# A change to a kernel

A Trainium2 kernel in Tile. Each change is traced through the code before it is run; then its result is given, and at the end why.

## The inputs

From the reference program:

~~~python
D_MODEL = 1024
BATCH = 1
SEQ = 1024
DEPTH = 2
DEC_BATCH = 1
DEC_SEQ = 64
PAST_LEN = 128
CHUNK = 64
N_A = DEPTH // 2
N_B = DEPTH - N_A
RMS_EPS = 1e-5
RW_HEAD = 64
RW_HEADS = D_MODEL // RW_HEAD
D_DECAY_LORA = 64
D_AAA_LORA = 64
D_GATE_LORA = 160
LNX_EPS = 64e-5
HEAD_DIM = 64
N_Q_HEADS = D_MODEL // HEAD_DIM
N_KV_HEADS = 4
GROUP = N_Q_HEADS // N_KV_HEADS
WINDOW = 128
WIN_CHUNKS = WINDOW // CHUNK
ROT_DIM = HEAD_DIM // 4
ROPE_THETA = 500000.0
ATTN_SCALE = 1.0 / math.sqrt(HEAD_DIM)
NEG_INF = -1e30
D_FF = ((8 * D_MODEL // 3 + 255) // 256) * 256
kernel_name = "yoco_rwkv7_swa_sink_stream_step"
_drawn_inputs = setup_inputs
def setup_inputs(seed: int = 0) -> dict:
    key = jax.random.key(seed)
    ks = iter(jax.random.split(key, 48))
    nrm = lambda shape, scale: jax.random.normal(next(ks), shape, jnp.float32) * scale
    gain = lambda shape: 1.0 + nrm(shape, 0.02)
    D = D_MODEL
    KVW = N_KV_HEADS * HEAD_DIM
    QW = N_Q_HEADS * HEAD_DIM
    return {
        "x_prompt": nrm((BATCH, SEQ, D), 1.0),
        "x_sample": nrm((DEC_BATCH, DEC_SEQ, D), 1.0),
        "state_wkv": nrm((N_A, DEC_BATCH, RW_HEADS, RW_HEAD, RW_HEAD), 0.5),
        "state_shift": nrm((N_A, DEC_BATCH, D), 1.0),
        "cache_k": nrm((DEC_BATCH, WINDOW, N_KV_HEADS, HEAD_DIM), 1.0),
        "cache_v": nrm((DEC_BATCH, WINDOW, N_KV_HEADS, HEAD_DIM), 1.0),
        "norm_mix": gain((DEPTH, D)),
        "norm_ffn": gain((DEPTH, D)),
        "rw_mu": jax.random.uniform(next(ks), (N_A, 6, D), jnp.float32),
        "rw_w_rkv": nrm((N_A, 3, D, D), D ** -0.5),
        "rw_w0": -1.5 + nrm((N_A, D), 1.0),
        "rw_w1": nrm((N_A, D, D_DECAY_LORA), D ** -0.5),
        "rw_w2": nrm((N_A, D_DECAY_LORA, D), 0.1 * D_DECAY_LORA ** -0.5),
        "rw_a0": nrm((N_A, D), 0.1),
        "rw_a1": nrm((N_A, D, D_AAA_LORA), D ** -0.5),
        "rw_a2": nrm((N_A, D_AAA_LORA, D), 0.5 * D_AAA_LORA ** -0.5),
        "rw_g1": nrm((N_A, D, D_GATE_LORA), D ** -0.5),
        "rw_g2": nrm((N_A, D_GATE_LORA, D), D_GATE_LORA ** -0.5),
        "rw_k_k": 0.85 + nrm((N_A, D), 0.02),
        "rw_k_a": gain((N_A, D)),
        "rw_r_k": nrm((N_A, RW_HEADS, RW_HEAD), 0.1),
        "rw_lnx_w": gain((N_A, D)),
        "rw_lnx_b": nrm((N_A, D), 0.02),
        "rw_w_o": nrm((N_A, D, D), D ** -0.5),
        "kv_norm": gain((D,)),
        "w_kv": nrm((D, 2 * KVW), D ** -0.5),
        "b_kv": nrm((2 * KVW,), 0.02),
        "w_q": nrm((N_B, D, QW), D ** -0.5),
        "b_q": nrm((N_B, QW), 0.02),
        "attn_sinks": nrm((N_B, N_KV_HEADS, GROUP), 1.0),
        "w_o": nrm((N_B, QW, D), QW ** -0.5),
        "b_o": nrm((N_B, D), 0.02),
        "ffn_w_in": nrm((DEPTH, D, 2 * D_FF), D ** -0.5),
        "ffn_w_out": nrm((DEPTH, D_FF, D), D_FF ** -0.5),
        "norm_final": gain((D,)),
    }
def setup_inputs(seed=0):
    import zlib
    import numpy as np
    out = dict(_drawn_inputs(seed))
    spreads = {}
    factors = {'norm_ffn': 2.966,
     'rw_w1': 6.173,
     'rw_w2': 5.738,
     'rw_k_k': 30.844,
     'rw_lnx_w': 4.653,
     'rw_lnx_b': 4.156,
     'kv_norm': 8.184,
     'b_kv': 8.128,
     'b_q': 8.0,
     'attn_sinks': 64.0,
     'b_o': 16.154,
     'norm_final': 23.221}
    for name, (base, spread) in spreads.items():
        noise = np.random.default_rng([zlib.crc32(name.encode()), seed]).standard_normal(out[name].shape)
        drawn = base * np.exp(spread * noise) if base else spread * noise
        out[name] = __import__('jax').numpy.asarray(drawn.astype(out[name].dtype))
    for name, factor in factors.items():
        out[name] = (out[name] * factor).astype(out[name].dtype)
    return out
~~~

## The kernel

This version passes the check below. Parts that the changes do not touch are left out, as marked.

~~~python
import math
from collections import deque, namedtuple
from contextlib import ExitStack
import concourse.bass as bass
import concourse.tile as tile
from concourse import mybir
from concourse._compat import with_exitstack
F32 = mybir.dt.float32
F32R = mybir.dt.float32r
AF = mybir.ActivationFunctionType
ALU = mybir.AluOpType
AX = mybir.AxisListType
PSUM = bass.MemoryType.PSUM
DRAM = bass.MemoryType.DRAM
EM05 = math.exp(-0.5)
LNX_EPS = 64e-5
def bc(ap, n):
    return ap.unsqueeze(len(ap.shape)).broadcast_to(list(ap.shape) + [n])
def mid(ap, n):
    return ap.unsqueeze(1).broadcast_to([ap.shape[0], n] + list(ap.shape[1:]))
class Two:
    def __init__(self, tc):
        self.tc, self.pe = tc, 0
    def at(self, pe, rest):
        self.pe, self.tc.cur_priority = int(pe * 1000000), int(rest * 1000000)
    def __enter__(self):
        self.rest, self.tc.cur_priority = self.tc.cur_priority, self.pe
    def __exit__(self, *a):
        self.pe, self.tc.cur_priority = self.tc.cur_priority, self.rest
        return False
class Rwkv:
    def __init__(self, tc, sb, ps, cst, scr):
        self.tc, self.nc, self.sb, self.ps, self.c, self.scr = tc, tc.nc, sb, ps, cst, scr
        self.n = 0
        self.two = Two(tc)
    def t(self, shape, tag, bufs=1, dt=F32):
        self.n += 1
        return self.sb.tile(shape, dt, name=f"r_{tag}_{self.n}", tag=tag, bufs=bufs)
    def p(self, shape, tag, bufs):
        self.n += 1
        return self.ps.tile(shape, F32, name=f"p_{tag}_{self.n}", tag=tag, bufs=bufs)
    def pp(self):
        return self.p([128, 512], "rp", 2)
    def pc(self):
        return self.p([128, 512], "rc", 2)
    def mm(self, *a, **k):
        with self.two:
            self.nc.tensor.matmul(*a, **k)
    def tr(self, *a):
        with self.two:
            self.nc.tensor.transpose(*a)
    def tmp(self, n=64):
        return self.t([128, 8, 65], "rt", 3)[:, :, :n]
    def start(self):
        nc = self.nc
        self.W = self.sb.tile([128, 8, 64], F32, name="W", tag="W", bufs=1)
        nc.gpsimd.memset(self.W, 0.0)
    def prep(self, ch):
        nc, c = self.nc, self.c
        V, S, G = nc.vector, nc.scalar, nc.gpsimd
        r = self.t([128, 8, 64], "r_r")
        k = self.t([128, 8, 64], "r_k")
        a = self.t([128, 8, 64], "r_a")
        s = self.t([128, 8, 64], "r_s", 2)
        flat = lambda x: x.rearrange("p a b -> p (a b)")
        for x, n in ((s, "s"), (k, "k"), (a, "a"), (r, "r")):
            nc.sync.dma_start(flat(x), self.scr[n][ch])
        kkr, sq = self.tmp(), self.tmp()
        G.tensor_tensor(out=kkr, in0=k, in1=bc(c["k_k"], 64), op=ALU.mult)
        S.activation(sq, kkr, AF.Square)
        pn = self.pp()[0:64, 0:16].rearrange("p (par j) -> p par j", par=2)
        for j in range(8):
            self.mm(pn[:, :, j], lhsT=sq[:, j, :], rhs=c["bd"][:, 0:128:64], start=True, stop=True)
        n4 = self.t([128, 32], "n4")
        for q in range(4):
# ... lines 76 to 78 left out
        V.reciprocal(out=n4, in_=n4)
        nl = self.t([128, 32], "nl", 3)
        V.transpose(out=nl, in_=n4)
        IP, P = s, self.tmp(65)
# ... lines 83 to 85 left out
        S.activation(IP, s, AF.Exp, scale=-1.0)
        PC = self.t([128, 8], "PC", 3)
        V.tensor_copy(PC, P[:, :, 63])
        AR = self.t([128, 8, 2, 64], "AR", 3)
        BK = self.t([128, 8, 2, 64], "BK")
        V.tensor_tensor(out=AR[:, :, 1, :], in0=r, in1=P, op=ALU.mult)
        kp = self.t([128, 8, 64], "rkr")
        V.scalar_tensor_tensor(out=kp, in0=a, scalar=-1.0, in1=bc(c["k_a"], 64), op0=ALU.add, op1=ALU.mult)
        V.scalar_tensor_tensor(out=kp, in0=kp, scalar=1.0, in1=k, op0=ALU.add, op1=ALU.mult)
        V.tensor_tensor(out=BK[:, :, 1, :], in0=kp, in1=IP, op=ALU.mult)
        V.tensor_tensor(out=a, in0=a, in1=kkr, op=ALU.mult)
        V.tensor_tensor(out=BK[:, :, 0, :], in0=a, in1=IP, op=ALU.mult)
        V.scalar_tensor_tensor(out=AR[:, :, 0, :], in0=kkr, scalar=-1.0, in1=Pex, op0=ALU.mult, op1=ALU.mult)
        G.tensor_tensor(out=kp, in0=kp, in1=r, op=ALU.mult)
        G.tensor_tensor(out=kp, in0=kp, in1=bc(c["r_k"], 64), op=ALU.mult)
        X = self.t([128, 16, 128], "G", 2)
        flat2 = lambda x: x.rearrange("p a b -> p (a b)")
        for g in range(2):
            ps = [self.pp().rearrange("p (a b) -> p a b", a=4) for _ in range(2)]
            for i in range(4):
                for par in range(2):
                    h = slice(64 * par, 64 * par + 64)
                    self.mm(ps[par][:, i, :], lhsT=flat2(BK[h, 4 * g + i]), rhs=flat2(AR[h, 4 * g + i]), start=True, stop=True)
            for par in range(2):
                V.tensor_tensor(out=X[:, 8 * par + 4 * g:8 * par + 4 * g + 4, :], in0=ps[par], in1=mid(c["mask"], 4), op=ALU.mult)
        vf = self.t([128, 8, 64], "vf", 3)
        nc.sync.dma_start(flat(vf), self.scr["v"][ch])
        pb = self.pp()
        self.mm(pb, lhsT=c["bd"], rhs=flat(kp), start=True, stop=True)
        V.tensor_tensor(out=flat(vf), in0=pb, in1=flat(vf), op=ALU.mult)
        return dict(AR=AR, BK=BK, X=X, PC=PC, vf=vf, nl=nl)
    def prep2(self, d):
        nc = self.nc
        V, S = nc.vector, nc.scalar
        AR, X = d["AR"], d["X"]
        d["W"] = self.inverse(X, d["nl"])
        Xh = X.rearrange("p (par j) t -> p j par t", par=2)
        V.tensor_copy(Xh[0:64, :, 0, 0:64], AR[0:64, :, 0, :])
        S.copy(Xh[0:64, :, 1, 0:64], AR[64:128, :, 0, :])
        flat2 = lambda x: x.rearrange("p a b -> p (a b)")
        BT = d["BT"] = self.t([128, 16, 64], "BT")
        ps = [self.pp().rearrange("p (a b) -> p a b", a=8) for _ in range(2)]
        for i in range(8):
            for par in range(2):
                h = slice(64 * par, 64 * par + 64)
                self.tr(ps[par][:, i, :], flat2(d["BK"][h, i]), self.c["id"][h, h])
        for par in range(2):
            S.copy(BT[:, 8 * par:8 * par + 8, :], ps[par])
    def inverse(self, X, nl):
        nc, c = self.nc, self.c
        V, S, G = nc.vector, nc.scalar, nc.gpsimd
        W = self.W
        Xh = X.rearrange("p (par j) t -> p j par t", par=2)
        st = self.t([128, 1024], "f4", 2)
        for q in range(4):
            d = 32 * (q % 2)
            src = Xh[d:d + 32, :, q // 2, d:d + 32].rearrange("p j t -> p t j").unsqueeze(2).broadcast_to([32, 32, 4, 8])
            S.copy(st[32 * q:32 * q + 32].rearrange("p (t g j) -> p t g j", g=4, j=8), src)
        N12 = self.t([128, 8, 32], "in12")
        S.copy(N12[0:32], Xh[0:32, :, 0, 32:64])
        S.copy(N12[64:96], Xh[0:32, :, 1, 32:64])
        NL = self.t([128, 1024], "f4", 2)
        V.transpose(out=NL, in_=st)
        NL = NL.rearrange("p (a b) -> p a b", a=32)
        V.tensor_tensor(out=NL, in0=NL, in1=mid(nl, 32), op=ALU.mult)
        one = NL.rearrange("p a b -> p (a b)")[:, 32:1024:66]
        ev = NL.rearrange("p (a two) b -> p a two b", two=2)
        Z = self.t([128, 1024], "f4", 2).rearrange("p (h c r b) -> p h c r b", h=2, c=4, r=4)
        tm = Z.rearrange("p h c r b -> p (h c r b)")[:, 0:512].rearrange("p (a b) -> p a b", b=32)
        V.tensor_tensor(out=tm, in0=bc(one, 32), in1=ev[:, :, 0, :], op=ALU.mult)
        V.tensor_tensor(out=ev[:, :, 1, :], in0=ev[:, :, 1, :], in1=tm, op=ALU.add)
# ... lines 157 to 170 left out
        XL = Z[:, :, 0]
        q4 = lambda x: x.rearrange("p h r (q f) -> p h (r q) f", f=4)[:, :, :, 0:2]
        V.tensor_copy(q4(XL), q4(Z[:, :, 3]))
        xe = XL.rearrange("p h r (a two) -> p h r a two", two=2)
        tm = Z[:, :, 1, :, 0:16]
        V.tensor_tensor(out=tm, in0=xe[:, :, :, :, 1], in1=one.unsqueeze(1).unsqueeze(1).broadcast_to([128, 2, 4, 16]), op=ALU.mult)
        V.tensor_tensor(out=xe[:, :, :, :, 0], in0=xe[:, :, :, :, 0], in1=tm, op=ALU.add)
        D3 = self.t([128, 3, 8, 32], "ixd")
        XD, WD, QT = D3[:, 0], D3[:, 1], D3[:, 2]
        for h in range(2):
            XO = Z[:, h, 1].rearrange("p a b -> p (a b)")
            V.transpose(out=XO, in_=XL[:, h].rearrange("p a b -> p (a b)"))
        for h in range(2):
            XO = Z[:, h, 1].rearrange("p a b -> p (a b)").rearrange("p (r g j) -> p j r g", r=4, g=4)
            V.tensor_copy(WD.rearrange("p j (r h g) -> p h j r g", r=4, h=2)[:, h], XO)
        V.transpose(out=XD.rearrange("p a b -> p (a b)"), in_=WD.rearrange("p a b -> p (a b)"))
# ... lines 187 to 190 left out
        ps = self.pc()[:, 0:256].rearrange("p (a b) -> p a b", a=8)
        for j in range(8):
            for lo in (0, 64):
                self.mm(ps[lo + 32:lo + 64, j, :], lhsT=N12[lo:lo + 32, j, :], rhs=XD[lo:lo + 32, j, :],
                                 start=True, stop=True)
        S.copy(QT[32:64], ps[32:64])
        V.tensor_copy(QT[96:128], ps[96:128])
        ps = self.pc()[:, 0:256].rearrange("p (a b) -> p a b", a=8)
        for j in range(8):
            for lo in (32, 96):
                self.mm(ps[lo - 32:lo, j, :], lhsT=QT[lo:lo + 32, j, :], rhs=WD[lo:lo + 32, j, :],
                                 start=True, stop=True)
        S.copy(W[0:32, :, 32:64], ps[0:32])
        V.tensor_copy(W[64:96, :, 32:64], ps[64:96])
        return W
    def chain(self, ch, d, M):
        nc = self.nc
        V, S, G = nc.vector, nc.scalar, nc.gpsimd
        sv = self.t([128, 16, 64], "sv")
        nc.sync.dma_start(sv[64:128].rearrange("p a b -> p (a b)"), self.scr["vt"][ch * 64:ch * 64 + 64, :])
        svh = sv.rearrange("p (j par) v -> p j par v", par=2)
        V.tensor_copy(svh[0:64, :, 0, :], M[0:64])
        S.copy(svh[0:64, :, 1, :], M[64:128])
        E = lambda x: x.rearrange("p (a b) -> p a b", a=8)
        Y, U0p = E(self.p([128, 512], "ry", 1)), E(self.pc())
        X, BT, W = d["X"], d["BT"], d["W"]
        heads = [(i, i // 2, slice(64 * (i % 2), 64 * (i % 2) + 64)) for i in range(16)]
        for i, j, h in heads:
            self.mm(U0p[h, j, :], lhsT=X[:, 8 * (i % 2) + j, 0:64], rhs=sv[:, i, :], start=True, stop=True)
        for i, j, h in heads:
            self.mm(Y[h, j, :], lhsT=d["AR"][h, j, 1, :], rhs=M[h, j, :], start=j == 0, stop=False)
        U0 = self.t([128, 8, 64], "yc")
        S.copy(U0, U0p)
        Up = E(self.pc())
        for i, j, h in heads:
            self.mm(Up[h, j, :], lhsT=W[h, j, :], rhs=U0[h, j, :], start=True, stop=True)
        V.tensor_copy(svh[0:64, :, 0, :], Up[0:64])
        S.copy(svh[0:64, :, 1, :], Up[64:128])
        Sp = E(self.pc())
        for i, j, h in heads:
            self.mm(Sp[h, j, :], lhsT=BT[:, 8 * (i % 2) + j, :], rhs=sv[:, i, :], start=True, stop=True)
        for i, j, h in heads:
            self.mm(Y[h, j, :], lhsT=X[:, 8 * (i % 2) + j, 64:128], rhs=sv[:, i, :], start=False, stop=j == 7)
        Mn = self.t([128, 8, 64], "M", 2)
        V.tensor_tensor(out=Mn, in0=Sp, in1=M, op=ALU.add)
        V.tensor_tensor(out=Mn, in0=Mn, in1=bc(d["PC"], 64), op=ALU.mult)
        return Mn, Y
    def post(self, ch, d, Y):
        nc, c = self.nc, self.c
        V, S, G = nc.vector, nc.scalar, nc.gpsimd
        flat = lambda x: x.rearrange("p a b -> p (a b)")
        vf, g = d["vf"], self.t([128, 8, 64], "g")
        nc.sync.dma_start(flat(g), self.scr["g"][ch])
        G.tensor_tensor(out=vf, in0=vf, in1=bc(c["lnx_b"], 64), op=ALU.add)
        G.tensor_tensor(out=vf, in0=vf, in1=g, op=ALU.mult)
        G.tensor_tensor(out=g, in0=g, in1=bc(c["lnx_w"], 64), op=ALU.mult)
        sm = self.t([128, 4, 8], "sm", 2)
        V.tensor_reduce(out=sm[:, 0, :], in_=Y, axis=AX.X, op=ALU.add)
        V.tensor_scalar(out=sm[:, 0, :], in0=sm[:, 0, :], scalar1=-1.0 / 64, scalar2=None, op0=ALU.mult)
        yc = self.t([128, 8, 64], "yc")
        V.tensor_tensor(out=yc, in0=Y, in1=bc(sm[:, 0, :], 64), op=ALU.add)
        S.activation(Y, yc, AF.Square)
        V.tensor_reduce(out=sm[:, 1, :], in_=Y, axis=AX.X, op=ALU.add)
        V.tensor_scalar(out=sm[:, 2, :], in0=sm[:, 1, :], scalar1=1.0 / 64, scalar2=LNX_EPS, op0=ALU.mult, op1=ALU.add)
        G.tensor_tensor(out=sm[:, 3, :], in0=sm[:, 2, :], in1=c["power"], op=ALU.pow)
        G.tensor_tensor(out=yc, in0=yc, in1=bc(sm[:, 3, :], 64), op=ALU.mult)
        for j in range(8):
            self.tr(Y[0:64, j, :], yc[0:64, j, :], c["id"][0:64, 0:64])
            self.mm(Y[64:128, j, :], lhsT=yc[64:128, j, :], rhs=c["id"][64:128, 64:128], start=True, stop=True)
        V.tensor_tensor(out=g, in0=Y, in1=g, op=ALU.mult)
        V.tensor_tensor(out=vf, in0=g, in1=vf, op=ALU.add)
        nc.sync.dma_start(self.scr["z"][ch], flat(vf))
LOW = (2.5, 4.5)
D, T_P, T_S, NCH = 1024, 1024, 64, 17
NF = 22
RMS_EPS = 1e-5
TA, TB, TBJ = 512, 576, 580
SOFF = 516
SCALE = 0.125
VEC = ("norm_mix0 norm_mix1 norm_ffn0 norm_ffn1 kv_norm norm_final mu0 mu1 mu2 mu3 mu4 mu5 "
       "a0 k_k k_a r_k lnx_w lnx_b b_q b_o shift b_kv sinks").split()
RING, EXTRA, EARLY = 11, 4, 13
Pair = namedtuple("Pair", "tag hi lo")
class Dense:
    def __init__(self, tc, sb, ps, c):
        self.tc, self.nc, self.sb, self.ps, self.c = tc, tc.nc, sb, ps, c
        self.n = self.turn = 0
        self.more = self.esb = None
        self.mixed = []
        self.spare, self.early = deque("x" * RING), deque()
    def t(self, shape, tag, bufs, dt=F32, sb=None):
        self.n += 1
        return (sb or self.sb).tile(shape, dt, name=f"{tag}_{self.n}", tag=tag, bufs=bufs)
    def st(self, w=584):
        return self.t([128, w], "st", 4)
    def tmp(self):
        return self.t([128, 580], "es", 4, sb=self.esb) if self.esb else self.st()
    def hx(self):
        return self.t([128, 584], "hx", 8)
    def bank(self):
        self.n += 1
        return self.ps.tile([128, 512], F32, name=f"dp_{self.n}", tag="dp", bufs=3)
    def raw(self):
        return self.t([128, 512], "wr", 3)
    def weight(self, src, rows=128, raw=None):
        return [self.piece(src[:, o:min(o + 512, src.shape[1])], rows, raw) for o in range(0, src.shape[1], 512)]
    def piece(self, src, rows=128, raw=None):
        nc = self.nc
        n = src.shape[1]
        hi, lo = self.t([128, 512], "wh", 6, F32R), self.t([128, 512], "wl", 6, F32R)
        self.turn += 1
        x, h, l = (raw or self.raw)()[:rows, :n], hi[:rows, :n], lo[:rows, :n]
        nc.sync.dma_start(x, src)
        nc.scalar.copy(h, x)
        (nc.gpsimd if self.turn % 3 == 0 else nc.vector).tensor_tensor(out=l, in0=x, in1=h, op=ALU.subtract)
        return h, l
    @staticmethod
    def part(w, o, n):
        h, l = w[o // 512]
        o %= 512
        return h[:, o:o + n], l[:, o:o + n]
    def pair(self, late=False):
        t = (self.early if self.early and not (late and self.spare) else self.spare).popleft()
        pool, bufs = {"x": (self.sb, RING), "m": (self.more, EXTRA), "e": (self.esb, EARLY)}[t]
        return Pair(t, *[self.t([128, 580], t + n, bufs, F32R, pool) for n in "hl"])
    def free(self, *pairs):
        for p in pairs:
            if p.tag != "e":
                self.spare.append(p.tag)
            elif self.esb:
                self.early.append(p.tag)
    def split(self, x, rows=128, eng=None, late=False):
        T = x.shape[1] if len(x.shape) == 2 else x.shape[1] * x.shape[2]
        p = self.pair(late)
        hi, lo = p.hi[:rows, :T], p.lo[:rows, :T]
        if len(x.shape) == 3:
            hi, lo = (y.rearrange("p (c t) -> p c t", t=64) for y in (hi, lo))
        self.nc.scalar.copy(hi, x)
        (eng or self.nc.vector).tensor_tensor(out=lo, in0=x, in1=hi, op=ALU.subtract)
        return p
    def mm(self, ps, parts):
        last = len(parts) - 1
        for i, (wh, wl, xh, xl) in enumerate(parts):
            self.nc.tensor.matmul(ps, lhsT=wh, rhs=xh, start=i == 0, stop=False)
            self.nc.tensor.matmul(ps, lhsT=wh, rhs=xl, start=False, stop=False)
            self.nc.tensor.matmul(ps, lhsT=wl, rhs=xh, start=False, stop=i == last)
    def full(self, src, xs, groups, evac):
        w = self.weight(src)
        for off, n in groups:
            ps = self.bank()[:, :n]
            self.mm(ps, [(*self.part(w, k * 128, 128), x.hi[:, off:off + n], x.lo[:, off:off + n]) for k, x in enumerate(xs)])
            evac(off, n, ps)
    def first(self, ws, xs, groups, evac):
        (off, n), = groups
        ps = [self.bank()[:, :n] for _ in ws]
        for k, x in enumerate(xs):
            for w, p in zip(ws, ps):
                (wh, wl), xh, xl = self.part(w, k * 128, 128), x.hi[:, off:off + n], x.lo[:, off:off + n]
                self.nc.tensor.matmul(p, lhsT=wh, rhs=xh, start=k == 0, stop=False)
                self.nc.tensor.matmul(p, lhsT=wl, rhs=xh, start=False, stop=False)
                self.nc.tensor.matmul(p, lhsT=wh, rhs=xl, start=False, stop=k == 7)
        for j, p in enumerate(ps):
            evac(j, off, n, p)
    def low(self, src, M, tag):
        nc, w = self.nc, self.t([128, 8, 2, M], tag, 1, F32R, self.esb)
        n = min(8, 512 // M)
        for k in range(0, 8, n):
            x, q = self.raw()[:, :n * M], slice(k, k + n)
            nc.sync.dma_start(x, src[:, k * M:k * M + n * M])
            x = x.rearrange("p (k m) -> p k m", m=M)
            nc.scalar.copy(w[:, q, 0, :], x)
            nc.vector.tensor_tensor(out=w[:, q, 1, :], in0=x, in1=w[:, q, 0, :], op=ALU.subtract)
        return w
    def low_banks(self, tag, groups):
        self.n += len(groups)
        return [self.ps.tile([128, 512], F32, name=f"lp_{self.n}_{i}", tag=tag, bufs=2) for i in range(len(groups))]
    def low_step(self, ps, w, k, x, groups):
        M = w.shape[3]
        wk = w[:, k].rearrange("p s m -> p (s m)")
        parts = [(0, 2 * M, x.hi), (0, M, x.lo)] if M <= 64 else [(0, M, x.hi), (M, 2 * M, x.hi), (0, M, x.lo)]
        if k == 7:
            parts.reverse()
        for (o, n), p in zip(groups, ps):
            for i, (a, b, y) in enumerate(parts):
                self.nc.tensor.matmul(p[:b - a, :n], lhsT=wk[:, a:b], rhs=y[:, o:o + n],
                                      start=k == 0 and i == 0, stop=k == 7 and i == len(parts) - 1)
    def low_sum(self, p, M, n):
        t = (self.t([128, 290], "ls", 2, sb=self.esb) if n <= 290 else self.tmp())[:M, :n]
        self.nc.scalar.copy(t, p[M:2 * M, :n])
        self.nc.vector.tensor_tensor(out=t, in0=p[:M, :n], in1=t, op=ALU.add)
        return t
    def behind(self, i, before):
        info = mybir.DependencyInfo(mybir.DependencyClass.Sync, mybir.DependencyReason.DATA)
        self.tc.add_manual_dep(i.ins, before.ins.name, info, reason="order")
    def stack(self, t, x, q):
        n = x.shape[0]
        self.nc.scalar.copy(t[:n, q], x)
        self.nc.vector.tensor_tensor(out=t[n:2 * n, q], in0=x, in1=t[:n, q], op=ALU.subtract)
class Norm:
    def __init__(self, dn, T, fast=False):
        self.dn, self.T, self.fast, self.k = dn, T, fast, 0
        self.blocks = [(b, o, min(128, T - o)) for b, o in enumerate(range(0, T, 128))]
    def add(self, x):
        dn, T, nc, k = self.dn, self.T, self.dn.nc, self.k
        self.k += 1
        if k == 0:
            self.acc = dn.t([128, 584], "lo", 2)
            nc.vector.tensor_tensor(out=self.acc[:, :T], in0=x, in1=x, op=ALU.mult)
            return
        sq = dn.tmp()
        nc.scalar.activation(sq[:, :T], x, AF.Square)
        e = nc.vector if self.fast or k in (2, 4, 6, 7) else nc.gpsimd
        e.tensor_tensor(out=self.acc[:, :T], in0=self.acc[:, :T], in1=sq[:, :T], op=ALU.add)
    def finish(self):
        dn, T, nc, c = self.dn, self.T, self.dn.nc, self.dn.c
        rn = dn.t([128, 8], "rn", 2)
        ps = dn.bank()
        for b, o, n in self.blocks:
            nc.tensor.matmul(ps[:n, b:b + 1], lhsT=self.acc[:, o:o + n], rhs=c["ones"][:, 0:1], start=True, stop=True)
        out = self.rs = dn.t([128, 584], "rstd", 1)
        full = T // 128
        for r, q in ((128, slice(0, full)), (T % 128, slice(full, full + 1))):
            if r and q.stop > q.start:
                nc.scalar.activation(rn[:r, q], ps[:r, q], AF.Sqrt, scale=1.0 / D, bias=c["eps_r"][:r])
                nc.vector.reciprocal(out=rn[:r, q], in_=rn[:r, q])
        dgs = dn.t([128, 584], "lo", 2)
        f, r = 128 * full, T % 128
        nc.vector.tensor_tensor(out=dgs[:, :f].rearrange("p (b q) -> p b q", q=128), in0=mid(c["id"], full), in1=bc(rn[:, 0:full], 128), op=ALU.mult)
        if r:
            nc.vector.tensor_scalar(out=dgs[:r, f:T], in0=c["id"][:r, :r], scalar1=rn[:r, full:full + 1], scalar2=None, op0=ALU.mult)
        yield
        for g, w, n in ((0, f, 128), (f, r, r)):
            if w:
                p = dn.bank()
                nc.tensor.matmul(p[:, :w], lhsT=c["ones"][:n, :], rhs=dgs[:n, g:g + w], start=True, stop=True)
                nc.scalar.copy(out[:, g:g + w], p[:, :w])
def go(job, *sides):
    for _ in job:
        for s in sides:
            next(s, None)
    for s in sides:
        for _ in s:
            pass
def several(n, gen):
    while True:
        for _ in range(n):
            if next(gen, gen) is gen:
                return
        yield
@with_exitstack
def tile_stream_step(ctx: ExitStack, tc: tile.TileContext, I, O):
    nc = tc.nc
    V, S, G = nc.vector, nc.scalar, nc.gpsimd
    cp = ctx.enter_context(tc.tile_pool(name="const", bufs=1))
    sb = ctx.enter_context(tc.tile_pool(name="dense", bufs=1))
    ps = ctx.enter_context(tc.tile_pool(name="psum", bufs=1, space=PSUM))
    dp = ctx.enter_context(tc.tile_pool(name="scratch", bufs=1, space=DRAM))
# ... lines 448 to 451 left out
    def load(half):
        hs = []
        for j in range(8):
            h = dn.hx()
            nc.sync.dma_start(h[:, 1:513], xin[half][:, j, :512])
            if half == "B":
                nc.sync.dma_start(h[:, SOFF + 1:SOFF + 65], xin[half][:, j, 512:576])
                G.memset(h[:, 513:SOFF + 1], 0.0)
            hs.append(h)
        return hs
    def const(n):
        c[n] = cp.tile(list(I[n].shape), F32, name="c_" + n, tag=n)
        nc.sync.dma_start(c[n], I[n])
    for n, w, x in (("eps_r", 1, RMS_EPS), ("power", 8, -0.5)):
        c[n] = cp.tile([128, w], F32, name=n, tag=n)
        G.memset(c[n], x)
    S.activation(cp.tile([128, 1], F32, name="warm", tag="warm"), c["eps_r"], AF.Sqrt)
    hA = load("A")
    const("id")
    vecs = cp.tile([128, 8 * len(VEC)], F32, name="vecs", tag="vecs")
    nc.sync.dma_start(vecs, I["vecs"])
    vec = {n: vecs[:, 8 * i:8 * i + 8] for i, n in enumerate(VEC)}
    c.update({n: vec[n] for n in ("k_k", "k_a", "r_k", "lnx_w", "lnx_b")})
    c["ones"] = cp.tile([128, 128], F32, name="ones", tag="ones")
    G.memset(c["ones"], 1.0)
    mu1 = cp.tile([128, 48], F32, name="mu1", tag="mu1")
    i0 = 8 * VEC.index("mu0")
    V.tensor_scalar(out=mu1, in0=vecs[:, i0:i0 + 48], scalar1=-1.0, scalar2=1.0, op0=ALU.mult, op1=ALU.add)
    scr = {n: dp.tile([NCH, 128, 512], F32, name="s_" + n, tag="s_" + n) for n in ("r", "k", "a", "g", "v", "z", "s")}
    scr["vt"] = dp.tile([NCH * 64, D], F32, name="s_vt", tag="s_vt")
    hlast = cp.tile([128, 8], F32, name="hlast", tag="hlast")
    shout = cp.tile([128, 2, 8], F32, name="shout", tag="shout")
    def put(name, half, j, stg):
        c0 = halves[half][2]
        dst = scr[name][c0:c0 + 8, :, j * 64:j * 64 + 64].rearrange("c p t -> p c t")
        nc.sync.dma_start(dst, stg[:, 0:512].rearrange("p (c t) -> p c t", t=64))
        if half == "B":
            nc.sync.dma_start(scr[name][16, :, j * 64:j * 64 + 64], stg[:, SOFF:SOFF + 64])
    def inputs(half, hs):
# ... lines 491 to 493 left out
        T = TA if half == "A" else TBJ
# ... lines 495 to 506 left out
        for j, h in enumerate(hs):
            if j in pool:
                G.tensor_tensor(out=h[:, 1:T + 1], in0=h[:, 1:T + 1], in1=rs[:, :T], op=ALU.mult)
            else:
                i = V.scalar_tensor_tensor(out=h[:, 1:T + 1], in0=h[:, 1:T + 1], scalar=vec["norm_mix0"][:, j:j + 1], in1=rs[:, :T],
                                           op0=ALU.mult, op1=ALU.mult)
                if half == "A" and j:
                    dn.behind(i, dn.mixed[j - 1])
            if half == "A":
# ... lines 516 to 526 left out
    def mix(hs, m, T, xs, late):
        for j, h in enumerate(hs):
            x = dn.tmp()[:, :T]
            S.activation(x, h[:, 1:T + 1], AF.Identity, scale=mu1[:, 8 * m + j:8 * m + j + 1])
            dn.mixed.append(V.scalar_tensor_tensor(out=x, in0=h[:, 0:T], scalar=vec[f"mu{m}"][:, j:j + 1], in1=x, op0=ALU.mult, op1=ALU.add))
            xs.append(dn.split(x, eng=G if j % (2 if T == TA else 4) else V, late=late))
            yield
    copy_out = {"A": V.tensor_copy, "B": S.copy}
    mixed = {"A": (TA, [(0, 512)]), "B": (TBJ, [(0, 290), (290, 290)])}
    def streamed(hs, half, name, step):
        for k, _ in enumerate(mixes(half, hs, name)):
            yield
            step(k, xs[half + name][k])
            dn.free(xs[half + name][k])
    def decay(half, hs):
        T, groups = mixed[half]
        c0 = halves[half][2]
        ps = dn.low_banks("rp", groups)
        yield from streamed(hs, half, "w", lambda k, x: dn.low_step(ps, low["w1"], k, x, groups))
        y = dn.pair(late=half == "B")
        for (o, n), p in zip(groups, ps):
            x, q = dn.low_sum(p, 64, n), slice(o, o + n)
            S.activation(x, x, AF.Tanh)
            dn.stack(y.hi, x, q)
# ... lines 551 to 553 left out
        def summed(hh, ch, n, sg):
            acc, out = dn.bank(), dn.st()
            for j in range(4):
                nc.tensor.matmul(acc[:, j * n:j * n + n], lhsT=sg[:n, j * 128:j * 128 + 128], rhs=c["tri"][:n, :n], start=True, stop=True)
            copy_out[half](out[:, :4 * n].rearrange("p (c j t) -> p c j t", j=4, t=64), acc[:, :4 * n].rearrange("p (j c t) -> p c j t", j=4, t=64))
            nc.sync.dma_start(scr["s"][ch:ch + n // 64, :, hh * 256:hh * 256 + 256].rearrange("c p f -> p c f"),
                              out[:, :4 * n].rearrange("p (c f) -> p c f", f=256))
# ... lines 561 to 564 left out
        for hh in range(2):
# ... lines 566 to 573 left out
            for b, (o, ch, n) in enumerate(blocks):
                p, sg = dn.bank(), dn.st()
                nc.tensor.matmul(p[:n, :], lhsT=y.hi[:, o:o + n], rhs=wa, start=True, stop=False)
                nc.tensor.matmul(p[:n, :], lhsT=y.lo[:97, o:o + n], rhs=wb[:97], start=False, stop=True)
                S.activation(sg[:n, :512], p[:n, :], AF.Sigmoid)
                if old:
# ... lines 580 to 585 left out
    def rate(half, hs, two):
        T, groups = mixed[half]
        ps = dn.low_banks("rc", groups)
        yield from streamed(hs, half, "a", lambda k, x: dn.low_step(ps, low["a1"], k, x, groups))
        two.append(dn.pair(late=half == "B"))
        y = two[0].hi
        for (o, n), p in zip(groups, ps):
            dn.stack(y, dn.low_sum(p, 64, n), slice(o, o + n))
        yield
        for j in range(8):
            if j % 2 == 0:
# ... lines 597 to 600 left out
                V.tensor_tensor(out=wb[:64], in0=x, in1=wa[:64], op=ALU.subtract)
            stg, m = dn.st(), slice(j % 2 * 128, j % 2 * 128 + 128)
            for o, n in groups:
                p = dn.bank()[:, :n]
                nc.tensor.matmul(p, lhsT=wa[:, m], rhs=y[:, o:o + n], start=True, stop=False)
                nc.tensor.matmul(p, lhsT=wb[:64, m], rhs=y[:64, o:o + n], start=False, stop=True)
                S.activation(stg[:, o:o + n], p, AF.Sigmoid, bias=vec["a0"][:, j:j + 1])
            put("a", half, j, stg)
            yield
    def gate(half, hs, two):
        T, groups = mixed[half]
        pa, pb = (dn.low_banks(t, groups) for t in ("rp", "rc"))
        def step(k, x):
            dn.low_step(pa, low["g1a"], k, x, groups)
            dn.low_step(pb, low["g1b"], k, x, groups)
        yield from streamed(hs, half, "g", step)
        sga, gb = dn.t([128, 584], "lo", 2), two[0].lo
        for (o, n), a, b in zip(groups, pa, pb):
            S.activation(sga[:, o:o + n], a[:, :n], AF.Sigmoid)
            x = dn.low_sum(b, 32, n)
            S.activation(x, x, AF.Sigmoid)
            dn.stack(gb, x, slice(o, o + n))
            S.copy(gb[64:96, o:o + n], x)
        ga = dn.split(sga[:, :T], late=half == "B")
        yield
        for j in range(8):
            if j % 2 == 0:
                x, wa, wb = dn.raw(), *(dn.t([128, 512], t, 6, F32R) for t in ("wh", "wl"))
                a, b = slice(0, 256), slice(256, 512)
                nc.sync.dma_start(x[:, a], I["g2a"][:, j * 128:j * 128 + 256])
                nc.sync.dma_start(x[:32, b], I["g2b"][:, j * 128:j * 128 + 256])
# ... lines 632 to 637 left out
            for o, n in groups:
                p, q = dn.bank()[:, :n], slice(o, o + n)
                nc.tensor.matmul(p, lhsT=wa[:96, 256 + m:256 + m + 128], rhs=gb[:96, q], start=True, stop=False)
                nc.tensor.matmul(p, lhsT=wa[:, m:m + 128], rhs=ga.hi[:, q], start=False, stop=False)
# ... lines 642 to 653 left out
                nc.tensor.transpose(p[:, b * 128:b * 128 + 128], stg[:, b * 128:b * 128 + 128], c["id"])
# ... lines 655 to 660 left out
                nc.tensor.transpose(p[:64, :128], stg[:, SOFF:SOFF + 64], c["id"])
# ... lines 662 to 685 left out
    def all(gen):
        for _ in gen:
            pass
    def take(n, gen):
        for _ in range(n):
            next(gen, None)
            yield
    def both(*gens):
        while [g for g in gens if next(g, g) is not g]:
            yield
    def held(gen):
        for _ in range(8):
            while not dn.spare:
                yield
            next(gen)
            yield
    def wait(n):
        for _ in range(n):
            yield
    def chain(*gens):
        for g in gens:
            yield from g
    def mixed_in(half, get, xs, res):
        T, groups, c0 = halves[half]
        for j in range(8):
            x = get()[:, :T]
            nc.sync.dma_start(x.rearrange("p (c t) -> p c t", t=64),
                              scr["z"][c0:c0 + T // 64, :, j * 64:j * 64 + 64].rearrange("c p t -> p c t"))
            xs.append(dn.split(x))
            nc.sync.dma_start(x, xin[half][:, j, :])
            res.append(x)
            yield
    def mix_out(half, xs, norm):
        T, groups, c0 = halves[half]
        for j, x in enumerate(norm.x):
            dn.full(I["rwo"][j], xs, groups,
                    lambda o, n, p: V.tensor_tensor(out=x[:, o:o + n], in0=p, in1=x[:, o:o + n], op=ALU.add))
            norm.add(x)
            if j == 7:
                dn.free(*xs)
            yield
    def fresh(half, x, fast=False):
        n = Norm(dn, halves[half][0], fast)
        n.x, n.rs = x, None
        return n
    def normed(norm, gain, xs):
        T = norm.T
        if norm.rs is None:
            yield from norm.finish()
            yield
        for j in range(8):
            x = dn.st()[:, :T]
            V.scalar_tensor_tensor(out=x, in0=norm.x[j][:, :T], scalar=vec[gain][:, j:j + 1], in1=norm.rs[:, :T],
                                   op0=ALU.mult, op1=ALU.mult)
            xs.append(dn.split(x, eng=G if j % 2 else V))
            yield
    class Ffn:
        def __init__(self, half, l, x, xs, keep=1):
            self.l, self.x, self.xs, self.keep, self.acts = l, x, xs, keep, {}
            self.T, self.groups, _ = halves[half]
        def up(self, f):
            xs = self.xs
            a, t = dn.pair(), {}
# ... lines 749 to 782 left out
        def main(self):
            for f in range(NF):
                self.up(f)
                if f % 2 == 0 and 0 < f <= NF - 2 * self.keep:
                    all(self.down(f - 2))
                yield
        def rest(self, norm):
            def add(m, _):
                norm.add(self.x[m][:, :self.T])
            for f in range(NF - 2 * self.keep, NF, 2):
                yield from self.down(f, after=add if f == NF - 2 else None)
    def final(half, norm, x, o=0):
        yield from norm.finish()
        rs = norm.rs
        yield
        n = norm.T
        for j in range(8):
            y = x[j][:, o:o + n]
            V.scalar_tensor_tensor(out=y, in0=y, scalar=vec["norm_final"][:, j:j + 1], in1=rs[:, :n], op0=ALU.mult, op1=ALU.mult)
            nc.sync.dma_start(O["y" + half][:, j, o:o + n], y)
            yield
    def prio(p):
        tc.cur_priority = int(p * 1000000)
    prio(0)
    ectx = ExitStack()
    dn.esb = ectx.enter_context(tc.tile_pool(name="early", bufs=1, side="right"))
# ... lines 809 to 811 left out
    first = inputs("A", hA)
# ... lines 813 to 818 left out
    two = {"A": [], "B": []}
# ... lines 820 to 833 left out
    rsb = rctx.enter_context(tc.tile_pool(name="rwkv", bufs=1, side="right"))
# ... lines 835 to 837 left out
    M = rw.t([128, 8, 64], "M", 2)
    G.memset(M, 0.0)
    def recur(chunks, M, base, low):
# ... lines 841 to 843 left out
        for i, ch in enumerate(chunks):
# ... lines 845 to 849 left out
            M, Y = rw.chain(ch, d, M)
# ... lines 851 to 857 left out
    M = recur(range(8), M, 1, LOW[0])
# ... lines 859 to 867 left out
    M = recur(range(8, 16), M, 3, LOW[1])
    nc.sync.dma_start(O["wkv_p"], M.rearrange("p a b -> p (a b)"))
    M = rw.t([128, 8, 64], "M", 2)
    nc.sync.dma_start(M.rearrange("p a b -> p (a b)"), I["s0"])
    M = recur([16], M, 3.5, LOW[1] + 0.4)
# ... lines 873 to 879 left out
    F = Ffn("A", 0, xA, x0)
    all(F.main())
    rctx.close()
    asb = ctx.enter_context(tc.tile_pool(name="attn", bufs=1, side="right"))
    A = Attention(tc, asb, ps, c, dn, vec, I, O)
    dn.more = asb
# ... lines 886 to 903 left out
    F = Ffn("B", 0, xB, x0)
# ... lines 905 to 921 left out
    F = Ffn("A", 1, xA, x0, keep=2)
# ... lines 923 to 931 left out
    F = Ffn("B", 1, xB, x0)
# ... lines 933 to 939 left out
class Attention:
    def __init__(self, tc, sb, ps, c, dn, vec, I, O):
        self.tc, self.nc, self.sb, self.ps, self.c, self.dn, self.vec, self.I, self.O = tc, tc.nc, sb, ps, c, dn, vec, I, O
        nc = self.nc
        t = lambda shape, n: sb.tile(shape, F32, name=n, tag=n, bufs=1)
        self.kT, self.kS = t([128, 2, T_P], "kT"), t([128, 2, 192], "kS")
        self.v, self.vC, self.vS = t([128, 8, 256], "vtok"), t([128, 256], "vC"), t([64, 256], "vS")
        self.swapped = t([128, 576], "swapped")
        nc.gpsimd.memset(self.swapped, 0.0)
        nc.sync.dma_start(self.kS[:, :, 0:128], I["ck"])
        nc.sync.dma_start(self.vC, I["cv"])
        self.n = 0
    def t(self, shape, tag, bufs):
        self.n += 1
        return self.sb.tile(shape, F32, name=f"a_{tag}_{self.n}", tag=tag, bufs=bufs)
    def rope(self, x, dst, T, groups, cs):
        nc, t = self.nc, self.swapped
        for a in (0, 64):
            nc.sync.dma_start(t[a:a + 8, :T], x[a + 8:a + 16, :T])
            nc.sync.dma_start(t[a + 8:a + 16, :T], x[a:a + 8, :T])
        nc.vector.tensor_tensor(out=t[:, :T], in0=t[:, :T], in1=cs[:, 1, :T], op=ALU.mult)
        for o, n, to in dst:
            a, b, y = cs[:, 0, o:o + n], t[:, o:o + n], x[:, o:o + n]
            if len(to.shape) == 3:
                a, b, y = (z.rearrange("p (c t) -> p c t", t=64) for z in (a, b, y))
            nc.gpsimd.tensor_tensor(out=to, in0=y, in1=a, op=ALU.mult)
            nc.vector.tensor_tensor(out=to, in0=to, in1=b, op=ALU.add)
    def angles(self, half, T):
        cs = self.t([128, 2, 576], "cs", 1)
        self.nc.sync.dma_start(cs[:, :, :T], self.I["cs" + half])
        return cs
    def keys(self, half, xs, hv, cs):
        nc, dn, I, O = self.nc, self.dn, self.I, self.O
# ... lines 973 to 983 left out
                nc.tensor.transpose(p[:, b * 128:b * 128 + 128], stg[:, b * 128:b * 128 + 128], self.c["id"])
# ... lines 985 to 987 left out
                nc.tensor.transpose(p[:64, :128], stg[:, 512:576], self.c["id"])
# ... lines 989 to 1010 left out
    def queries(self, half, xs, hv, cs):
        T, groups, _ = hv
        q = self.q = self.t([128, 9, 8, 64], "q", 1)
        yield from self.late(self.I["wq"], 8, xs, groups, "b_q",
                             lambda j, stg: self.rope(stg, [(0, T, q[:, :T // 64, j, :])], T, groups, cs))
    def attend(self, half):
        for i in range(8 if half == "A" else 9):
            self.chunk(half, i, self.q)
    def chunk(self, half, i, q):
        nc, dn, c = self.nc, self.dn, self.c
        V, S, G = nc.vector, nc.scalar, nc.gpsimd
# ... lines 1022 to 1031 left out
        for m in range(2):
            sc = []
            mx = self.t([128, 6, 4], "mx", 2)
            for par in range(2):
                self.n += 1
                p = self.ps.tile([128, 512], F32, name=f"sc_{self.n}", tag="rc", bufs=2)[:, :2 * nk].rearrange("p (a k) -> p a k", a=2)
# ... lines 1038 to 1049 left out
            P = []
# ... lines 1051 to 1061 left out
            po = self.ps.tile([128, 512], F32, name=f"po_{self.n}", tag="ry", bufs=1)[:, :256]
            eTs = []
            for par in range(2):
# ... lines 1065 to 1069 left out
                pt = self.ps.tile([128, 512], F32, name=f"pt_{self.n}", tag="rp", bufs=2).rearrange("p (s g q) -> p s g q", s=2, g=2)
# ... lines 1071 to 1073 left out
                        nc.tensor.transpose(pt[0:n, si, g, :], e[:, g, at:at + n], c["id"])
# ... lines 1075 to 1083 left out
    def outputs(self, hv, xs):
        T, q = hv[0], self.q
        for j in range(8):
            xs.append(self.dn.split(q[:, :T // 64, j, :]))
            yield
    def out(self, xs, x, hv, norm):
        nc, dn, I = self.nc, self.dn, self.I
        T, groups, _ = hv
        for j in range(8):
            dn.full(I["wo"][j], xs, groups,
                    lambda o_, n, p: nc.vector.scalar_tensor_tensor(
                        out=x[j][:, o_:o_ + n], in0=p, scalar=self.vec["b_o"][:, j:j + 1], in1=x[j][:, o_:o_ + n],
                        op0=ALU.add, op1=ALU.add))
            norm.add(x[j][:, :T])
            if j == 7:
                dn.free(*xs)
            yield
# ... lines 1101 to 1105 left out
    tiles = lambda w: w.reshape(8, 128, -1, 128).transpose(2, 1, 0, 3).reshape(-1, 128, 1024)
# ... lines 1107 to 1141 left out
def _constants():
# ... lines 1143 to 1147 left out
    mask = np.tile(np.concatenate([exc, inc], 1), (2, 1))
# ... lines 1149 to 1153 left out
    def cs(pos):
        ang = pos.astype(f32)[:, None] * inv[None, :]
        out = np.zeros((128, 2, len(pos)), f32)
        out[:, 0] = 1
        for b in (0, 8, 64, 72):
            out[b:b + 8, 0], out[b:b + 8, 1] = np.cos(ang).T, np.sin(ang).T * (1 if b % 64 else -1)
        return out
# ... lines 1161 to 1163 left out
_OUT = {"yA": (128, 8, 512), "yB": (128, 8, 576), "wkv_p": (128, 512), "wkv_s": (128, 512), "shift_p": (128, 8), "shift_s": (128, 8),
        "k_p": (128, 2, 128), "k_s": (128, 2, 128), "v_p": (128, 256), "v_s": (128, 256)}
def _unlay(o):
    import numpy as np
    tok = lambda x: x.transpose(2, 1, 0).reshape(-1, D)
    yA, yB = tok(o["yA"]), tok(o["yB"])
    wkv = lambda x: x.reshape(2, 64, 8, 64).transpose(2, 0, 3, 1).reshape(1, 1, 16, 64, 64)
    key = lambda x: x.transpose(2, 1, 0).reshape(1, 128, 4, 64)
    val = lambda x: x.reshape(1, 128, 4, 64)
    sh = lambda x: x.T.reshape(1, 1, D)
    r = (np.concatenate([yA, yB[:512]], 0)[None], yB[512:][None], wkv(o["wkv_p"]), sh(o["shift_p"]), key(o["k_p"]), val(o["v_p"]),
         wkv(o["wkv_s"]), sh(o["shift_s"]), key(o["k_s"]), val(o["v_s"]))
    return tuple(np.ascontiguousarray(x) for x in r)
def kernel(**inputs):
    import concourse.bacc as _bacc
    import concourse.tile as _tile
    from concourse.bass_utils import run_bass_kernel_spmd as _run
    nc = _bacc.Bacc("TRN2", target_bir_lowering=False, num_devices=1)
    arrays = _lay(inputs)
    I = {n: nc.dram_tensor("in_" + n, x.shape, mybir.dt.from_np(x.dtype), kind="ExternalInput").ap() for n, x in arrays.items()}
    O = {n: nc.dram_tensor("out_" + n, s, F32, kind="ExternalOutput").ap() for n, s in _OUT.items()}
    with _tile.TileContext(nc, schedule_with_timeline_sim=True) as tc:
        tile_stream_step(tc, I, O)
    r = _run(nc, [{"in_" + n: x for n, x in arrays.items()}], core_ids=[0])
    return _unlay({n: r.results[0]["out_" + n] for n in _OUT})
~~~

## The check

Each version is built for the chip and then run in the instruction-level simulator with its race detector on. The run must end, and the outputs must be finite and agree with the reference within bounds. A version can fail by a data race, a semaphore race, a deadlock, NaN or inf, wrong values, a read of memory that it has not written, or a refusal by the build. The simulator fills memory that was never written with NaN and refuses most reads of bytes that still belong to an earlier tile. Tile gives a tile its slot at its first write; tiles of one tag take their slots in the order in which the code first writes them, while other ready work may be reordered; a deadlock over slots is found when the kernel is built.

## Change 1, to the kernel above

~~~diff
--- before.py
+++ after.py
@@ -45,7 +45,7 @@
         return self.p([128, 512], "rc", 2)
     def mm(self, *a, **k):
         with self.two:
-            self.nc.tensor.matmul(*a, **k)
+            return self.nc.tensor.matmul(*a, **k)
     def tr(self, *a):
         with self.two:
             self.nc.tensor.transpose(*a)
@@ -124,13 +124,11 @@
         S.copy(Xh[0:64, :, 1, 0:64], AR[64:128, :, 0, :])
         flat2 = lambda x: x.rearrange("p a b -> p (a b)")
         BT = d["BT"] = self.t([128, 16, 64], "BT")
-        ps = [self.pp().rearrange("p (a b) -> p a b", a=8) for _ in range(2)]
-        for i in range(8):
-            for par in range(2):
-                h = slice(64 * par, 64 * par + 64)
-                self.tr(ps[par][:, i, :], flat2(d["BK"][h, i]), self.c["id"][h, h])
-        for par in range(2):
-            S.copy(BT[:, 8 * par:8 * par + 8, :], ps[par])
+        for g in range(2):
+            ps = self.pp()
+            for i in range(4):
+                self.tr(ps[:, 128 * i:128 * i + 128], flat2(d["BK"][:, 4 * g + i]), self.c["id"])
+            S.copy(flat2(BT[:, 8 * g:8 * g + 8, :]), ps)
     def inverse(self, X, nl):
         nc, c = self.nc, self.c
         V, S, G = nc.vector, nc.scalar, nc.gpsimd
@@ -217,20 +215,28 @@
         heads = [(i, i // 2, slice(64 * (i % 2), 64 * (i % 2) + 64)) for i in range(16)]
         for i, j, h in heads:
             self.mm(U0p[h, j, :], lhsT=X[:, 8 * (i % 2) + j, 0:64], rhs=sv[:, i, :], start=True, stop=True)
-        for i, j, h in heads:
-            self.mm(Y[h, j, :], lhsT=d["AR"][h, j, 1, :], rhs=M[h, j, :], start=j == 0, stop=False)
+        out = lambda j, par: Y[64 * (j % 2):64 * (j % 2) + 64, j // 2 * 2 + par, :]
+        def seen(par):
+            h = slice(64 * par, 64 * par + 64)
+            return [self.mm(out(j, par), lhsT=d["AR"][h, j, 1, :], rhs=M[h, j, :], start=par == 0 and j < 2, stop=False) for j in range(8)]
+        even = seen(0)
         U0 = self.t([128, 8, 64], "yc")
         S.copy(U0, U0p)
         Up = E(self.pc())
         for i, j, h in heads:
             self.mm(Up[h, j, :], lhsT=W[h, j, :], rhs=U0[h, j, :], start=True, stop=True)
-        V.tensor_copy(svh[0:64, :, 0, :], Up[0:64])
+        up = V.tensor_copy(svh[0:64, :, 0, :], Up[0:64])
         S.copy(svh[0:64, :, 1, :], Up[64:128])
         Sp = E(self.pc())
         for i, j, h in heads:
-            self.mm(Sp[h, j, :], lhsT=BT[:, 8 * (i % 2) + j, :], rhs=sv[:, i, :], start=True, stop=True)
-        for i, j, h in heads:
-            self.mm(Y[h, j, :], lhsT=X[:, 8 * (i % 2) + j, 64:128], rhs=sv[:, i, :], start=False, stop=j == 7)
+            self.mm(Sp[h, j, :], lhsT=BT[:, i, :], rhs=sv[:, i, :], start=True, stop=True)
+        odd = seen(1)
+        for i, first in ((up, even[-1]), (odd[0], up)):
+            info = mybir.DependencyInfo(mybir.DependencyClass.Sync, mybir.DependencyReason.DATA)
+            self.tc.add_manual_dep(i.ins, first.ins.name, info, reason="rows")
+        for q in range(0, 8, 2):
+            for j, par in ((q, 0), (q + 1, 0), (q, 1), (q + 1, 1)):
+                self.mm(out(j, par), lhsT=X[:, 8 * par + j, 64:128], rhs=sv[:, 2 * j + par, :], start=False, stop=q == 6 and par == 1)
         Mn = self.t([128, 8, 64], "M", 2)
         V.tensor_tensor(out=Mn, in0=Sp, in1=M, op=ALU.add)
         V.tensor_tensor(out=Mn, in0=Mn, in1=bc(d["PC"], 64), op=ALU.mult)
@@ -254,9 +260,8 @@
         V.tensor_scalar(out=sm[:, 2, :], in0=sm[:, 1, :], scalar1=1.0 / 64, scalar2=LNX_EPS, op0=ALU.mult, op1=ALU.add)
         G.tensor_tensor(out=sm[:, 3, :], in0=sm[:, 2, :], in1=c["power"], op=ALU.pow)
         G.tensor_tensor(out=yc, in0=yc, in1=bc(sm[:, 3, :], 64), op=ALU.mult)
-        for j in range(8):
-            self.tr(Y[0:64, j, :], yc[0:64, j, :], c["id"][0:64, 0:64])
-            self.mm(Y[64:128, j, :], lhsT=yc[64:128, j, :], rhs=c["id"][64:128, 64:128], start=True, stop=True)
+        for q in range(0, 8, 2):
+            self.tr(flat(Y[:, q:q + 2, :]), flat(yc[:, q:q + 2, :]), c["id"])
         V.tensor_tensor(out=g, in0=Y, in1=g, op=ALU.mult)
         V.tensor_tensor(out=vf, in0=g, in1=vf, op=ALU.add)
         nc.sync.dma_start(self.scr["z"][ch], flat(vf))
~~~

### Trace

1. The hunks, in order.
- `mm`: returns the matmul instruction.
- `prep2`: `BT` is filled by eight 128×128 transposes, four per "rp" tile, instead of sixteen 64-row ones. The middle index of `BT` changes meaning.
- `chain`: `Y` ("ry", one bank) gets a new layout through `out(j, par)`. The first half of its accumulation splits into `seen(0)` and `seen(1)`. `Sp` reads `BT[:, i, :]`. Two Sync edges are added. The X matmuls are reordered, with new flags.
- `post`: four full transposes of `yc` pairs into `Y` replace eight transposes and eight identity matmuls.

2. `BT` layout. `BK` is [128, 8, 2, 64], partition = (par, channel).
- `flat2(d["BK"][:, 4*g+i])` is [128, 128], columns (two, t).
- Its transpose has partitions (two, t) and columns (par, channel). It lands at `ps[:, 128*i:128*i+128]`; i = 3 ends at column 512, the end of the bank.
- `flat2(BT[:, 8*g:8*g+8, :])` is 512 contiguous columns. Column 128·i + 64·par + c maps to index 8g + 2i + par = 2j + par, with j = 4g + i.
- In `heads`, j = i // 2 and par = i % 2, so i = 2j + par. Head 5 (j = 2, par = 1): g = 0, inner i = 2, columns 320:384, index 5. Head 15: g = 1, inner i = 3, index 8 + 7 = 15.
- `BT[:, i, :]` therefore holds what `BT[:, 8*par + j, :]` held before, and all 16 indices are written.
- The transposes use all 128 rows, each with its own columns, and nothing accumulates. Each "rp" tile is drained by its `S.copy` and depends on no later tile, so two slots suffice. `c["id"]` is sliced `[64:128, 64:128]` in the old code and used whole in other transposes, so it is 128×128.

3. `out(j, par)` by hand: partitions 64·(j % 2) upward, slot j // 2 · 2 + par.
- (0,0): partitions 0:64, slot 0. (1,0): 64:128, slot 0. (0,1): 0:64, slot 1. (1,1): 64:128, slot 1.
- (4,1): 0:64, slot 5. (7,0): 64:128, slot 6. (7,1): 64:128, slot 7.
- The sixteen (half, slot) pairs are distinct and cover the bank. Output partitions are t, columns are v, shape [64, 64].

4. Are the operands legal? `lhsT=d["AR"][h, j, 1, :]` and `rhs=M[h, j, :]` both start at 64·par, which sets the row tile. The output starts at 64·(j % 2), which sets the column tile. The Trainium skill, "TensorE: Matmul & The Clock Gate", takes the row position from the operands' start partition and the column position from the output's, each at 0/32/64/96. Positions (0,64) and (64,0) are among these.

5. Written-bits of `Y`. The Trainium skill, "PSUM — Partial Sum Buffer", states that a first matmul clears the bits of the whole bank on the quadrants it writes, and a later one overwrites where the bit is clear and adds where it is set.
- `seen(0)`, j = 0: `start` true, clears quadrants 0–1, writes slot 0. j = 1: `start` true, clears quadrants 2–3, writes slot 0. The second clear does not touch the first half.
- j = 2..7, par 0: slots 2, 4, 6, bits clear, overwrite.
- `seen(1)`: no start, slots 1, 3, 5, 7, bits still clear, overwrite. `Up` and `Sp` in between, and `U0p` before, are "rc" tiles in other banks, so their starts clear nothing here.
- The X loop adds onto set bits: `lhsT=X[:, 8*par+j, 64:128]`, `rhs=sv[:, 2*j+par, :]`, the same operands as before, since i = 2j + par. q = 0 covers (0,0), (1,0), (0,1), (1,1); q = 6 ends with (6,1), (7,1).
- `stop=q == 6 and par == 1` is true for (6,1) on the lower half and (7,1) on the upper, the last write of each half. Two starts, two stops.
- Does the order hold? For par 0, (0,0) precedes (2,0) as writes of the same tile; matmuls start and complete in program order by that page. `odd` follows `even` through step 6.

6. Bank conflict. The same page warns that different row tiles must not write one bank × quadrant at once. `even` uses rows 0:64 and `odd` rows 64:128, and both now write quadrants 0–3 of `Y`.
- The edges: `(up, even[-1])` makes the VectorE copy wait for the last even matmul; `(odd[0], up)` makes the first odd matmul wait for that copy. The argument order matches `behind`: `add_manual_dep(i.ins, before.ins.name, ...)`.
- Are `even[0..6]` covered? They precede `even[-1]` on TensorE and complete in order. `odd[1..7]` follow `odd[0]`, if Tile keeps written order there. Both sets write the one tile `Y`, priorities from `Two` rise in code order, and all of a set's inputs (`AR`, `M`) are ready together, so nothing favours a swap. `odd[1]` writes another half than `odd[0]`, which leaves a small doubt.
- The old code had row tile 0 write only quadrants 0–1 and row tile 64 only 2–3, so it needed no edge.
- The X matmuls use all 128 rows, directly after 64-row matmuls into the same bank. They occupy the rows of both tiles, so they are not a disjoint row tile running beside `odd`.

7. Do the edges close a cycle? `even` needs `AR`, `M` and the "ry" slot, freed by the previous `post`. `up` needs `Up` and now `even[-1]`. `odd[0]` needs `up`. All point forward in code order. `up` now waits on the previous `post` releasing `Y` while holding "rc" slots. `U0` shares tag "yc" (one buffer) with that `post`'s `yc`, so `U0` already waited for its transposes; only `V.tensor_tensor(out=g, in0=Y, ...)` is added, which needs no "rc" slot. The call order in `recur` is left out. The single "ry" slot requires the previous `post` to finish with its `Y` before this `Y` is written in either version.

8. `post`. The statistics are per (partition, slot): `tensor_reduce` over X gives [128, 8], one value per head and token in either layout. `c["power"]` is constant −0.5.
- `flat(yc[:, q:q+2, :])`: partitions (j % 2, t), columns (par, v), with j = q + j % 2.
- Transposed: partitions (par, v), columns (j % 2, t), written to `Y[:, q:q+2, :]`, so slot q + j % 2 = j. For q = 6: partition 64 + v, slot 7 holds head (7, 1).
- This is the layout of `g` and `vf`: partition (par, v), slot j, column t. The old code produced the same.
- Each transpose overwrites 128 columns of its own. `Y` held squares, read earlier by `tensor_reduce`; `yc` depends on that through `sm[:, 3, :]`, and Tile tracks the read.

9. Space. No tile, tag or `bufs` changes. `M` is still read by `odd` before `Mn`, which takes the other "M" slot.

10. Weighing. The index maps of `BT` and `Y` are consistent from writer to reader, the flags give one start and one stop per half, and no cycle appears. The riskiest new access is `odd = seen(1)` writing the bank × quadrants of `even` from the other row tile; the two `add_manual_dep` edges through `up` close it. The remaining doubt is a bank conflict if the scheduler lifts a later odd matmul, or at the 64-row to 128-row boundary. The forecast is a pass.

Verdict before the run: it passes the check (chance of passing: 80 in 100).

### Result

The version passed the check.

## Why change 1 passed

A near version failed with a data race:

~~~text
PsumBankConflict: PSUM bank conflict (core 0): PE WRITE(p_ry_55_2823) and the earlier PE WRITE(p_ry_55_2823) both use PSUM bank 7, partitions 0-31, and nothing orders them: the earlier instruction is PE instruction #1050 and engine PE is only synchronized with PE instructions through #1028. PSUM collision: two Tensor Engine matmuls from different row tiles (stationary operands at SBUF partitions 0 and 64, tiling mode 64x64) write the same PSUM bank quadrant (partitions 0-63 and 0-63) without ordering. The PE array runs different row tiles of one tiling mode concurrently; on trn2 this is NRT error 1004 (PSUM_COLLISION) at 4 or more fp32 columns per matmul and silently wrong sums at 1-2 column [cut]
~~~

From that version to this one:

~~~diff
--- before.py
+++ after.py
@@ -226,12 +226,13 @@
         for i, j, h in heads:
             self.mm(Up[h, j, :], lhsT=W[h, j, :], rhs=U0[h, j, :], start=True, stop=True)
-        odd = seen(1)
-        info = mybir.DependencyInfo(mybir.DependencyClass.Sync, mybir.DependencyReason.DATA)
-        self.tc.add_manual_dep(odd[0].ins, even[-1].ins.name, info, reason="rows")
-        V.tensor_copy(svh[0:64, :, 0, :], Up[0:64])
+        up = V.tensor_copy(svh[0:64, :, 0, :], Up[0:64])
         S.copy(svh[0:64, :, 1, :], Up[64:128])
         Sp = E(self.pc())
         for i, j, h in heads:
             self.mm(Sp[h, j, :], lhsT=BT[:, i, :], rhs=sv[:, i, :], start=True, stop=True)
+        odd = seen(1)
+        for i, first in ((up, even[-1]), (odd[0], up)):
+            info = mybir.DependencyInfo(mybir.DependencyClass.Sync, mybir.DependencyReason.DATA)
+            self.tc.add_manual_dep(i.ins, first.ins.name, info, reason="rows")
         for q in range(0, 8, 2):
             for j, par in ((q, 0), (q + 1, 0), (q, 1), (q + 1, 1)):
~~~

The new layout `out(j, par)` lets both row tiles write the same partitions of the single "ry" bank: `seen(0)` has its operands at partitions 0:64, `seen(1)` at 64:128, and both write `Y[0:64]` and `Y[64:128]`. The Trainium skill, "PSUM — Partial Sum Buffer", states that different row tiles must not write one bank × quadrant at once and that software must order them. The message states the same rule. The kernel before the change was protected by `Y[h, j, :]`, which tied each row tile to its own half.

The near version had one edge, from `even[-1]` to `odd[0]`, both on TensorE. Its message names two PE writes of `p_ry_55_2823` in bank 7, stationary operands at partitions 0 and 64, outputs at 0-63. The earlier one is #1050, and PE is synchronized only through #1028. The pair is an `even` matmul and an `odd` one, since only `seen` writes this tile from 64-row operands. The edge within one engine therefore left no completion wait covering that write.

The passing version routes the order through VectorE with `((up, even[-1]), (odd[0], up))`. `up` waits for the last even matmul to complete, and `odd[0]` waits for `up`. The two edges state this order whatever the scheduler does. The move of `odd` behind `Sp` may give it as well where the code order is kept, since `Sp` reads the `sv` that `up` writes; each alone was not run. The chip was not run.

The trace in hindsight. The forecast was right. Step 6 decided it: it found the row-tile conflict on `Y` and closed it with the two edges through `up`. It did not say why a direct TensorE-to-TensorE edge would fall short; the near version shows that it does. 

The pass settles, for this schedule in the simulator, both doubts of step 10: a later odd matmul lifted above `odd[0]`, and the 64-row to 128-row boundary. It also excludes the cycle examined in step 7, which rested on the left-out call order in `recur`. Step 6's "nothing favours a swap" was a guess about the scheduler. Step 2 inferred the 128×128 shape of `c["id"]` from its uses, with `_constants` mostly left out.

To carry over. When a new PSUM layout lets matmuls of one tiling mode with stationary operands at partitions 0 and 64 write the same bank and quadrant, check that a wait or an explicit drain holds the later set until real completion of the earlier set. A manual edge between two TensorE instructions did not give that here, while a chain through a VectorE instruction passed.
